# A change to a kernel

A Trainium2 kernel in raw Bass. Each change is traced through the code before it is run; then its result is given, and at the end why.

## The inputs

From the reference program:

~~~python
D_MODEL = 1024
BATCH = 1
SEQ = 256
DEPTH = 2
N_MIXERS = 2
N_META = 16
GRID_W = 64
NA_KH = 8
NA_KW = 16
NA_HEADS = 16
NA_HEAD_DIM = D_MODEL // NA_HEADS
DA_HEADS = 8
DA_HEAD_DIM = D_MODEL // (2 * DA_HEADS)
T5_BUCKETS = 32
T5_MAX_DIST = 128
Q_BLOCK = 128
D_FF = int(math.ceil(8 * D_MODEL / 3 / 128)) * 128
FFN_RES = 0.5
RMS_EPS = 1e-6
N_A_LAYERS = (DEPTH + 1) // 2
N_B_LAYERS = DEPTH // 2
DEPTH_2 = 1
CHUNK = 64
RW_HEADS = 8
RW_HEAD_DIM = 64
RW_WIDTH = RW_HEADS * RW_HEAD_DIM
RW_DECAY_LORA = 64
RW_AAA_LORA = 64
RW_GATE_LORA = 128
RW_GN_EPS = 64e-5
ML_HEADS = 4
ML_HEAD_DIM = 128
ML_WIDTH = ML_HEADS * ML_HEAD_DIM
ML_CONV = 4
ML_NORM_EPS = 1e-5
N_BRANCH = 2
PEER_HEADS = 8
PEER_KEYS = 128
PEER_EXPERTS = PEER_KEYS * PEER_KEYS
PEER_QDIM = 256
PEER_HALF = PEER_QDIM // 2
PEER_TOPK = 16
PEER_TOKEN_BLOCK = 128
RW_COLS = 3 * RW_WIDTH + RW_DECAY_LORA + RW_AAA_LORA + RW_GATE_LORA
ML_COLS = 4 * ML_WIDTH + 2 * ML_HEADS
GATE_COLS = N_BRANCH * D_MODEL
def setup_inputs(seed=0):
    out = dict(first_inputs(seed))
    for name, value in second_inputs(seed + 1).items():
        if name != "x":
            out[name + "_2"] = value
    return out
def setup_inputs(seed=0):
    import zlib
    import numpy as np
    out = dict(_drawn_inputs(seed))
    spreads = {}
    factors = {'da_subln_g': 4.03,
     'norm1_g_2': 6.213,
     'rw_a0_2': 6.694,
     'rw_k_k_2': 36.72,
     'rw_k_a_2': 5.085,
     'rw_gn_w_2': 64.0,
     'rw_gn_b_2': 64.0,
     'ml_conv_q_b_2': 200.0,
     'ml_conv_k_b_2': 200.0,
     'ml_b_i_2': 64.0,
     'ml_norm_w_2': 64.0,
     'gate_b_2': 8.0,
     'norm2_g_2': 50.24,
     'final_g_2': 21.571,
     'rw_w0_2': 4.647,
     'rw_w_up_2': 8.0,
     'ml_conv_q_w_2': 8.0,
     'ml_conv_k_w_2': 8.0,
     'ml_b_f_2': 21.501,
     'peer_w_q_2': 3.575,
     'peer_sub_keys_2': 3.46,
     'peer_u_2': 4.238,
     'peer_v_2': 3.545}
    for name, (base, spread) in spreads.items():
        noise = np.random.default_rng([zlib.crc32(name.encode()), seed]).standard_normal(out[name].shape)
        drawn = base * np.exp(spread * noise) if base else spread * noise
        out[name] = __import__('jax').numpy.asarray(drawn.astype(out[name].dtype))
    for name, factor in factors.items():
        out[name] = (out[name] * factor).astype(out[name].dtype)
    return out
~~~

## The kernel

This version passes the check below. Parts that the changes do not touch are left out, as marked.

~~~python
import math
from contextlib import ExitStack
import numpy as np
import concourse.bass as bass
from concourse import mybir
F32 = mybir.dt.float32
F32R = mybir.dt.float32r
U32 = mybir.dt.uint32
ALU = mybir.AluOpType
ACT = mybir.ActivationFunctionType
AX = mybir.AxisListType
P = 128
D = 1024
KD = D // P
SEQ = 256
META = 16
T = SEQ + META
# ... lines 18 to 25 left out
CH = 64
# ... lines 27 to 51 left out
SLOTS = 4
SLOT_COLS = 11 * P
COLUMNS = {}
_at = 0
for _name, _n in [("norm_g", 12 * 8), ("norm1_g", 8), ("norm2_g", 8), ("b_qk", 16), ("b_o", 8), ("mu", 14),
                  ("w0", 4), ("a0", 4), ("k_k", 4), ("k_a", 4), ("r_k", 4), ("cq_w", 16), ("cq_b", 4),
                  ("ck_w", 16), ("ck_b", 4), ("gate_b", 16), ("ml_w", 4), ("gn_w", 4), ("gn_b", 4),
                  ("subln", 1), ("eps", 1)]:
# ... lines 60 to 66 left out
        self.sem = sem
# ... lines 68 to 87 left out
    last, fills, first = [None] * SLOTS, [0] * SLOTS, 0
    for w in stream:
        w.first = first
        w.held = list(last)
        w.fills_before = list(fills)
# ... lines 93 to 117 left out
def program(nc, a, out, dump=None):
    dump = dump or {}
    with ExitStack() as whole:
        def sb_in(ctx, name, shape, dt=F32):
            return ctx.enter_context(nc.sbuf_tensor(name, shape, dt))
# ... lines 123 to 125 left out
        ring = sb_in(whole, "ring", [P, SLOTS, SLOT_COLS])
# ... lines 127 to 129 left out
        ones = sb_in(whole, "ones", [P, P])
        def col(name, i):
            return cols[:, COLUMNS[name][0] + i:COLUMNS[name][0] + i + 1]
        ring_full = [tally(f"ring_full_{s}") for s in range(SLOTS)]
# ... lines 134 to 137 left out
        hi_done, lo_done = tally("hi_done"), tally("lo_done")
# ... lines 139 to 143 left out
        W = {name: Weights(a[name], n) for name, n in marks.items()}
# ... lines 145 to 179 left out
        def pe_linear(pe, w, parts, rhs, kt, ntok, nbuf, bank0=0):
# ... lines 181 to 210 left out
META_BATCHES = [(0, 12), (12, 4)]
def first_block(nc, a, env):
    whole, sb_in, ps, h2, cols, W, col, ident, ones = (
        env[x] for x in ("whole", "sb_in", "ps", "h", "cols", "W", "col", "ident", "ones"))
    ring, ring_full, hi_done, lo_done, loaded = (env[x] for x in ("ring", "ring_full", "hi_done", "lo_done", "loaded"))
    V, A = nc.vector, nc.scalar
    def flags(*names):
        own.extend(nc.alloc_semaphore(name="f_" + n) for n in names)
        return own[-len(names):]
# ... lines 220 to 223 left out
    first = {name: W[name].first for name in stages}
# ... lines 225 to 232 left out
    used, taken = flags("used", "taken")
    (y_squared, y_summed, y_std, y_inv, h_new, x_hi, x_lo, h_squared, h_summed, h_std, h_inv) = flags(
        "y_squared", "y_summed", "y_std", "y_inv", "h_new", "x_hi", "x_lo", "h_squared", "h_summed", "h_std", "h_inv")
    h_raised, h_back, y_gathered, h_gathered, eps_squared = flags("h_raised", "h_back", "y_gathered", "h_gathered", "eps_squared")
    silued, producted, hidden_hi, hidden_lo = flags("silued", "producted", "hidden_hi", "hidden_lo")
    (inv_turned, inv_kept, q_scaled, scored, softened, exped, summed_up, normed, turned, turn_kept, pv_done, o_hi_done, o_lo_done) = flags(
        "inv_turned", "inv_kept", "q_scaled", "scored", "softened", "exped", "summed_up", "normed", "turned", "turn_kept", "pv_done",
        "o_hi_done", "o_lo_done")
    bias_in = flags("bias_in_0", "bias_in_1", "bias_in_2")
    meta_in, meta_zero, m_scored, m_shifted, m_exped, m_normed, m_turned, m_kept, m_pv, m_hi, m_lo = flags(
# ... lines 243 to 249 stand in the diff
        sb_in(ctx, "y_space", [P, KD, T])
        parts = [sb_in(ctx, "w_hi", [P, SLOTS, SLOT_COLS], F32R)]
        sb_in(ctx, "inv_space", [P, T])
        spare = sb_in(ctx, "spare", [P, (W_IN_PARTS_AT - (nc.sbuf_base - base)) // 4])
        x = [sb_in(ctx, f"x_{part}", [P, KD, T], F32R) for part in ("hi", "lo")]
# ... lines 255 to 257 left out
        sq = sb_in(ctx, "sq", [P, KD, T])
# ... lines 259 to 281 left out
        for part in ("hi", "lo"):
# ... lines 283 to 287 left out
        gated, silu, upped, product = (spots[name] for name in ("gated", "silu", "upped", "product"))
# ... lines 289 to 305 left out
            return t.rearrange("p (b t) -> p b t", t=P + META)[:, :, 0:P]
# ... lines 307 to 312 stand in the diff
        def ahead_of(b):
            return 3 if b in (1, 4) else 2
        def sp_program(sp):
            def item(n):
                if n >= SLOTS:
                    sp.wait_ge(lo_done.sem, n - SLOTS + 1)
                sp.dma_start(ring[:, n % SLOTS, 0:width[n]], source[n]).then_inc(ring_full[n % SLOTS].sem, 16)
            def bias_of(i, m):
                if m >= 3:
                    sp.wait_ge(softened, UNITS * i + 2 * m - 4)
                elif m == 0:
                    sp.wait_ge(used, first[("na_v", "da_v")[i]])
                nk = (176 * 2, T)[i]
                sp.dma_start(bias[:, m % 3, :, 0:nk], a[("na_bias", "da_bias")[i]][m]).then_inc(bias_in[m % 3], 16)
# ... lines 327 to 337 stand in the diff
                for i, kind in enumerate(("na", "da")):
                    ahead = n - qk_items[i]
                    if ahead == 0 and i == 0:
                        sp.wait_ge(used, first["na_v"])
# ... lines 342 to 349 left out
        def pe_program(pe):
            def products(slot, t, k, bank, ntok, rhs, start, stop):
                for n, (left, right) in enumerate(TERMS):
                    mm = nc.tensor.matmul(ps[:, bank, 0:ntok], parts[left][:, slot, t * P:(t + 1) * P], rhs[right][:, k, 0:ntok],
                                          start=start and n == 0, stop=stop and n == 2)
                return mm
# ... lines 356 to 366 left out
            def h_sum(b, k):
                pe.wait_ge(h_squared, KD * b + k + 1)
                mm = sum_of(7, sq[:, k, 0:stream(b)[1]], k == 0 and b == 0, k == KD - 1)
                if k == KD - 1:
                    mm.then_inc(h_summed, 1)
# ... lines 372 to 388 left out
            def side_by_side(n0, banks, k, ntok, rhs):
                for n, bank in enumerate(banks):
                    if k == 0:
                        pe.wait_ge(lo_done.sem, n0 + n + 1)
                    mm = products((n0 + n) % SLOTS, k, k, bank, ntok, rhs, k == 0, k == KD - 1)
                    if k == KD - 1:
                        mm.then_inc(used, 1)
            def ffn(n, b):
# ... lines 397 to 404 stand in the diff
                            pe.wait_ge(lo_done.sem, n0 + m + 1)
# ... lines 406 to 421 stand in the diff
                    whole_item(n0 + i, i % 6, ntok, x)
                    if i == 3 and b:
                        h_sum_gathered(b)
                n0, taken0 = first[f"down_{n}"], taken_before[f"down_{n}"]
# ... lines 426 to 439 left out
            def attention(i, b):
# ... lines 441 to 487 left out
                def scores(u):
# ... lines 489 to 656 left out
        def act_program(act):
            def split_hi(n):
                if n >= n_items:
                    ahead = n - n_items
                    act.wait_ge(ring_full[ahead].sem, 16 * (W["w_in"].fills_before[ahead] + 1))
                    act.wait_ge(used, first["down_3"])
                    A.activation(w_in_parts[0][:, ahead, :], ring[:, ahead, 0:D], ACT.Copy).then_inc(hi_done.sem, 1)
                    return
                act.wait_ge(ring_full[n % SLOTS].sem, 16 * (n // SLOTS + 1))
                if n >= SLOTS:
                    act.wait_ge(used, n - SLOTS + 1)
                A.activation(parts[0][:, n % SLOTS, 0:width[n]], ring[:, n % SLOTS, 0:width[n]], ACT.Copy).then_inc(hi_done.sem, 1)
# ... lines 669 to 675 left out
            def boundary(b, n_next):
                stem, ntok = stream(b)
# ... lines 678 to 684 left out
                if b in RAISED:
                    act.wait_ge(y_std, b)
                    if b == 5:
                        A.activation(to_rows(inv_h[:, 0:SEQ]), by_columns(std[:, 0:SEQ]), ACT.Square, scale=math.sqrt(EPS * D / P)).then_inc(eps_squared, 1)
                    else:
                        A.activation(inv_h[:, 0:T], std[:, 0:T], ACT.Square, scale=math.sqrt(EPS * D / P)).then_inc(eps_squared, 1)
                for k in range(KD):
                    if b:
                        act.wait_ge(h_new, KD * (b - 1) + k + 1)
# ... lines 694 to 704 stand in the diff
                act.wait_ge(h_summed, b + 1)
                if b:
                    A.activation(inv_h[:, 0:ntok], ps[:, 7, 0:ntok], ACT.Sqrt, scale=1.0 / D).then_inc(h_std, 1)
                else:
                    A.activation(inv_h[:, 0:ntok], ps[:, 7, 0:ntok], ACT.Sqrt, scale=1.0 / D, bias=eps).then_inc(h_std, 1)
# ... lines 710 to 739 left out
            def attention(i, b):
# ... lines 741 to 795 left out
                def meta_hi(batch):
                    h0, nh = META_BATCHES[batch]
# ... lines 798 to 843 left out
                n0 = first[f"{kind}_o"]
                for m in range(KD):
                    act.wait_ge(used, n0 + m + 1)
                    y_square(b + 1, m, (0, 1, 7, 2, 3, 4, 5, 0)[m], col("b_o", m) if local else None)
# ... lines 848 to 853 stand in the diff
            attention(0, 1)
# ... lines 855 to 858 left out
        def dve_program(dve):
            link = Chain(dve, Tally(v_link))
            def split_lo(n):
                if n >= n_items:
                    ahead = n - n_items
                    dve.wait_ge(hi_done.sem, n + 1)
                    dve.wait_ge(h_new, KD * 5)
                    V.tensor_tensor(w_in_parts[1][:, ahead, :], ring[:, ahead, 0:D], w_in_parts[0][:, ahead, :].bitcast(F32),
                                    ALU.subtract).then_inc(lo_done.sem, 1)
                    return
                dve.wait_ge(hi_done.sem, n + 1)
                V.tensor_tensor(parts[1][:, n % SLOTS, 0:width[n]], ring[:, n % SLOTS, 0:width[n]],
                                parts[0][:, n % SLOTS, 0:width[n]].bitcast(F32), ALU.subtract).then_inc(lo_done.sem, 1)
# ... lines 872 to 876 left out
            def lower(b, k):
                stem, ntok = stream(b)
# ... lines 879 to 901 left out
            def boundary(b, n_next):
                stem, ntok = stream(b)
# ... lines 904 to 924 left out
                def new_x(k):
                    dve.wait_ge(x_hi, KD * b + k + 1)
                    V.scalar_tensor_tensor(out=x[1][:, k, 0:ntok], in0=stem[:, k, 0:ntok], scalar=col(g_in(b)[0], g_in(b)[1] + k),
                                           in1=x[0][:, k, 0:ntok].bitcast(F32), op0=ALU.mult, op1=ALU.subtract).then_inc(x_lo, 1)
                if b:
                    new_h(0)
# ... lines 931 to 943 stand in the diff
                elif b:
                    gather_h_at_once(b)
                for n in range(n_next + 1, n_next + 1 + ahead_of(b)):
                    split_lo(n)
# ... lines 948 to 995 left out
            def attention(i, b):
# ... lines 997 to 1009 left out
                turned_at = 6 if local else 5
                for item in range(3, 8 if local else 6):
# ... lines 1012 to 1023 stand in the diff
                if local:
                    V.memset(meta_t[:, :], 0.0).then_inc(meta_zero, 1)
                else:
                    lam_rows = rows[:, ROWS_A["lambda"][0]:ROWS_A["lambda"][0] + 256].rearrange("p (a b c) -> p a b c", a=2, b=2)
                    link(V.tensor_tensor(sq[:, 0, 0:128].rearrange("p (a c) -> p a c", a=2), lam_rows[:, :, 0, :], lam_rows[:, :, 1, :], ALU.mult))
                    link(V.tensor_reduce(lam[:, 0:2], sq[:, 0, 0:128].rearrange("p (a c) -> p a c", a=2), AX.X, ALU.add))
# ... lines 1030 to 1085 left out
                def meta_shift(batch):
                    h0, nh = META_BATCHES[batch]
# ... lines 1088 to 1133 left out
                if not local:
# ... lines 1135 to 1145 left out
                    def scale_heads(quarter):
                        two = slice(2 * quarter, 2 * quarter + 2)
                        for tile in range(2):
                            part = o_tok[:, tile, 256 * quarter:256 * quarter + 256].rearrange("p (m c) -> p m c", c=P)
# ... lines 1150 to 1179 left out
                n0 = first[f"{kind}_o"]
                for m in range(KD):
                    take_y(b + 1, m, (0, 1, 7, 2, 3, 4, 5, 0)[m], 1.0, col("b_o", m) if local else None)
                    gather_y(b + 1, m)
# ... lines 1184 to 1189 stand in the diff
            ffn(1, 2)
            ffn(2, 3)
# ... lines 1192 to 1217 left out
def second_block(nc, a, out, env):
    h, stored = env["h"], env["stored"]
    dump = env["dump"]
    def save(name, src):
        if name in dump:
# ... lines 1223 to 1226 left out
                    sp.wait_ge(stored.sem, stored.at(16))
# ... lines 1228 to 1234 stand in the diff
W_IN_ORDER = [12, 13, 4, 5, 6, 7, 0, 1, 2, 3] + list(range(8, 12)) + list(range(14, Z_TILES))
N_SPLIT = 3
W_IN_PARTS_AT = 32 * 1024 + 64
# ... lines 1238 to 1262 stand in the diff
    V, A = nc.vector, nc.scalar
    w = W["w_in"]
    DV = P + 1
    AFTER, NOT_BEFORE, LEVEL, LEVEL_T, EYE = 0, 1, 2, 8, 9
    H4 = [P, 4, SEQ]
    def flags(*names):
        return [whole.enter_context(nc.semaphore("x_" + n)) for n in names]
    used, taken, x_hi, x_lo, squared, summed, rooted, inv_done, consts_in, link_v, link_a, zeroed = flags(
# ... lines 1271 to 1274 left out
    gates = sb_in(keep, "gates", [P, 16, SEQ])
    y_rw_at = nc.sbuf_base
    y_rw = [sb_in(keep, f"y_rw_{part}", H4, F32R) for part in ("hi", "lo")]
    y_ml_at = nc.sbuf_base
    y_ml = [sb_in(keep, f"y_ml_{part}", H4, F32R) for part in ("hi", "lo")]
    with ExitStack() as c:
# ... lines 1281 to 1319 left out
        state_new, state, rhs, sa = (sb_in(c, n, [P, 256]) for n in ("state_new", "state", "rw_rhs", "rw_sa"))
# ... lines 1321 to 1324 left out
        small = sb_in(c, "ml_small", [P, 16, 16])
# ... lines 1326 to 1331 stand in the diff
        k_bar, r, v = zs[:, 2:6, :], zs[:, 6:10, :], zs[:, 10:14, :]
# ... lines 1333 to 1337 left out
        mix = over("ml_mix", [P, 8, DV], ld_at)
        level_l = over("level_l", [P, NCH, 256], ldinv_at)
        ml_tok_k = over("ml_tok_k", [P, 8, P], a_at)
        so = over("ml_so", H4, kk_at)
# ... lines 1342 to 1346 left out
        scores, scores_t = over("ml_scores", [P, 8, CH], ldinv_at), over("ml_scores_t", [P, 8, CH], ldinv_at + 8 * CH * 4)
# ... lines 1348 to 1358 left out
        before, until = ld[:, :, :, 0:CH], ld[:, :, :, 1:CH + 1]
# ... lines 1360 to 1387 left out
        def pe_program(pe):
            def products(n, k, bank):
                for j, (left, right) in enumerate(TERMS):
                    mm = nc.tensor.matmul(ps[:, bank, 0:SEQ], parts[left][:, n % N_SPLIT, k * P:(k + 1) * P], x[right][:, k, :],
                                          start=(k == 0 and j == 0), stop=(k == KD - 1 and j == 2))
                return mm
            def x_sum(k):
                pe.wait_ge(squared, k + 1)
                mm = nc.tensor.matmul(ps[:, 7, 0:SEQ], ones[:, :], sq[:, k, :], start=(k == 0), stop=(k == KD - 1))
                if k == KD - 1:
                    mm.then_inc(summed, 1)
            def tile(slot):
                pe.wait_ge(lo_done.sem, w.first + slot + 1)
# ... lines 1401 to 1406 stand in the diff
                pe.wait_ge(consts_in, 16 * 9)
# ... lines 1408 to 1430 left out
            def turn(n):
# ... lines 1432 to 1614 left out
            def phase(name):
                what, *n = name.split()
                n = [int(t) for t in n]
                if what == "lora":
                    lora()
                elif what == "kk_sum":
                    kk_sum()
                elif what == "kk":
                    kk_wide()
                elif what == "turn":
                    turn(*n)
                elif what == "bonus":
                    bonus()
                elif what == "prod":
                    prod(*n)
                elif what == "inv":
                    inv_step(*n)
                elif what == "rec":
                    rec(*n)
                elif what == "gn_back":
                    gn_back()
                elif what == "if_in":
                    if_in()
                elif what == "if_cum":
                    if_cum()
                elif what == "if_wide":
                    if_wide()
                elif what == "v_turn":
                    ml_turn(ml_v, (s["shift_done"], 1), s["v_turned"])
                elif what == "k_turn":
                    ml_turn(ml_k, (s["v_kept"], 2), s["k_turned"])
                elif what == "scores":
                    qk()
                elif what == "s_turn":
                    s_turn()
                elif what == "state":
                    local(*n)
                elif what == "mix":
                    mix_in(*n)
                elif what == "ln_back":
                    ln_back()
# ... lines 1656 to 1675 left out
        def act_program(act):
            link = Chain(act, Tally(link_a))
            def split_hi(n):
                if n >= w.n:
                    return
                act.wait_ge(ring_full[n % SLOTS].sem, 16 * (w.fills_before[n % SLOTS] + n // SLOTS + 1))
                if n >= N_SPLIT:
                    act.wait_ge(used, n - N_SPLIT + 1)
                A.activation(parts[0][:, n % N_SPLIT, :], ring[:, n % SLOTS, 0:D], ACT.Copy).then_inc(hi_done.sem, 1)
# ... lines 1685 to 1729 left out
            def turn(n):
# ... lines 1731 to 1743 left out
            def rec(ch, hop):
# ... lines 1745 to 1747 left out
            def gn_mean():
                act.wait_ge(s["gn_centred"], 1)
                A.activation(t1[:, :, :], y[:, :, :], ACT.Square).then_inc(s["gn_squared"], 1)
            def gn_var():
                act.wait_ge(s["gn_var"], 1)
                A.activation(rw_small[:, 1, :], rw_small[:, 1, :], ACT.Sqrt).then_inc(s["gn_root"], 1)
            def gn_back():
# ... lines 1755 to 1758 left out
            def rw_out():
# ... lines 1760 to 1762 left out
            def silu():
# ... lines 1764 to 1766 left out
            def if_in():
# ... lines 1768 to 1771 left out
            def if_exp():
# ... lines 1773 to 1778 left out
            def v_turn():
                for n in range(2):
                    act.wait_ge(s["v_turned"], n + 1)
                    A.activation(ml_tok_v[:, 4 * n:4 * n + 4, 0:P], ps[:, 6 + n, :].rearrange("p (g v) -> p g v", g=4), ACT.Copy).then_inc(s["v_kept"], 1)
            def k_turn():
                for n in range(2):
                    act.wait_ge(s["k_turned"], n + 1)
                    A.activation(ml_tok_k[:, 4 * n:4 * n + 4, :].rearrange("p g v -> p (g v)"), ps[:, 6 + n, :], ACT.Copy, scale=float(P) ** -0.5).then_inc(s["k_kept"], 1)
# ... lines 1787 to 1795 stand in the diff
                act.wait_ge(s["ln_var"], 1)
                A.activation(tmp, tmp, ACT.Sqrt).then_inc(s["ln_root"], 1)
            def ml_out():
                for two in range(2):
                    act.wait_ge(s["ml_out"], two + 1)
                    A.activation(y_ml[0][:, 2 * two:2 * two + 2, :], so[:, 2 * two:2 * two + 2, :], ACT.Copy).then_inc(s["ml_hi"], 1)
# ... lines 1802 to 1808 left out
            def phase(name):
# ... lines 1810 to 1841 left out
                elif what == "if_exp":
                    if_exp()
                elif what == "v_turn":
                    v_turn()
                elif what == "k_turn":
# ... lines 1847 to 1852 stand in the diff
                    ln_var()
                elif what == "ml_out":
                    ml_out()
                elif what == "gates":
                    gate_sigmoid(*n)
            for k in range(KD):
                act.wait_ge(h_new, k + 1)
                A.activation(x[0][:, k, :], h[:, k, :], ACT.Copy, scale=col("norm1_g", k)).then_inc(x_hi, 1)
                A.activation(sq[:, k, :], h[:, k, :], ACT.Square).then_inc(squared, 1)
            split_hi(3)
# ... lines 1863 to 1869 stand in the diff
                    phase(name)
        def tile_mu(slot):
            return W_IN_ORDER[slot]
        def dve_program(dve):
            link = Chain(dve, Tally(link_v))
            def split_lo(n):
                if n >= w.n:
                    return
                dve.wait_ge(hi_done.sem, w.first + n + 1)
                V.tensor_tensor(parts[1][:, n % N_SPLIT, :], ring[:, n % SLOTS, 0:D], parts[0][:, n % N_SPLIT, :].bitcast(F32),
                                ALU.subtract).then_inc(lo_done.sem, 1)
# ... lines 1881 to 1994 left out
            def rec(ch, hop):
# ... lines 1996 to 2010 left out
            def gn_mean():
# ... lines 2012 to 2014 left out
                V.tensor_tensor(flat(y), flat(y), wide(mean), ALU.subtract).then_inc(s["gn_centred"], 1)
            def gn_var():
# ... lines 2017 to 2022 stand in the diff
            def rw_out():
                for two in range(2):
                    part = (slice(None), slice(2 * two, 2 * two + 2), slice(None))
# ... lines 2026 to 2031 stand in the diff
                    V.tensor_tensor(y_rw[1][part], yn[part], y_rw[0][part].bitcast(F32), ALU.subtract)
            def if_in():
# ... lines 2034 to 2037 left out
            def if_cum():
                dve.wait_ge(s["soft"], 1)
                V.scalar_tensor_tensor(out=c2(lf), in0=f_pre, scalar=0.0, in1=c2(tmp), op0=ALU.min, op1=ALU.subtract).then_inc(s["lf_ready"], 1)
            def if_wide():
# ... lines 2042 to 2046 left out
            def if_max():
# ... lines 2048 to 2059 left out
            def if_exp():
# ... lines 2061 to 2076 left out
            def k_weigh():
# ... lines 2078 to 2100 left out
            def ln_mean():
                dve.wait_ge(s["den_abs"], 1)
                link(V.tensor_tensor(den, den, floor, ALU.max))
                link(V.reciprocal(inv_den, den))
                link(V.tensor_tensor(ml_y[:, :, :], mix[:, :, 0:P], over_v(inv_den), ALU.mult))
                link(V.tensor_reduce(inv_den, ml_y[:, :, :], AX.X, ALU.add))
                link(V.tensor_scalar(inv_den, inv_den, 1.0 / P, None, ALU.mult))
                V.tensor_tensor(ml_y[:, :, :], ml_y[:, :, :], over_v(inv_den), ALU.subtract).then_inc(s["ln_centred"], 1)
            def ln_var():
# ... lines 2110 to 2115 stand in the diff
            def ml_out():
                dve.wait_ge(s["ln_back"], 1)
                dve.wait_ge(s["so_done"], 1)
                for hd in range(MH):
                    m, e = divmod(hd, 2)
                    done = V.scalar_tensor_tensor(out=so[:, hd, :], in0=ps[:, 6 + e, 256 * m:256 * m + 256], scalar=col("ml_w", hd), in1=so[:, hd, :],
# ... lines 2122 to 2127 stand in the diff
                    V.tensor_tensor(y_ml[1][part], so[part], y_ml[0][part].bitcast(F32), ALU.subtract)
            def constants():
# ... lines 2130 to 2137 left out
            def phase(name):
# ... lines 2139 to 2163 left out
                    inv_step(*n)
                elif what == "rec":
# ... lines 2166 to 2171 stand in the diff
                    rw_out()
                elif what == "if_in":
                    if_in()
                elif what == "if_cum":
                    if_cum()
# ... lines 2177 to 2212 left out
            split_lo(3)
            dve.wait_ge(rooted, 1)
# ... lines 2215 to 2227 stand in the diff
                sp_program(sp)
# ... lines 2229 to 2233 left out
                act_program(act)
            @block.vector
            def _(dve):
                dve_program(dve)
    return y_rw, y_ml, gates
PROJECT = ["P0", "P1", "P2", "A0", "P3", "P4", "A1", "P5", "P6", "A2", "P7", "B4", "A3", "B5", "B6", "B7"] + [f"Q{i}" for i in range(16)]
NEW_H = [4, 0, 1, 2, 3, 5, 6, 7]
Q_BANKS = (5, 6, 7, 0, 1, 2, 3)
def project(nc, a, env, y, gates, inputs, past_inputs):
    whole, sb_in, ps, h, W, col, ones = (env[x] for x in ("whole", "sb_in", "ps", "h", "W", "col", "ones"))
# ... lines 2244 to 2250 stand in the diff
        "used", "gated", "merged_sum", "merged_hi", "merged_lo", "h_new", "x_hi", "x_lo", "squared", "summed", "rooted", "inv_done",
        "q_taken", "tok_ready", "tok_hi")
    with ExitStack() as c:
        tok = [inputs["tok_hi"], inputs["tok_lo"]]
        iota_k, q, keys = (inputs[n] for n in ("iota_k", "queries", "sub_keys"))
        merged = [sb_in(c, f"merged_{part}", [P, KD, SEQ], F32R) for part in ("hi", "lo")]
        branch = sb_in(c, "branch", [P, 2, 2, SEQ])
        sb_in(c, "inputs_space", [P, (past_inputs - nc.sbuf_base) // 4])
        parts = [sb_in(c, f"project_{part}", [P, NB, D], F32R) for part in ("hi", "lo")]
        x = [sb_in(c, f"x_q_{part}", [P, KD, SEQ], F32R) for part in ("hi", "lo")]
        total = sb_in(c, "branch_sum", [P, 2, SEQ])
        sq = sb_in(c, "sq_q", [P, KD, SEQ])
        normed = sb_in(c, "normed", [P, KD, SEQ])
        std, inv = sb_in(c, "std_q", [P, SEQ]), sb_in(c, "inv_q", [P, SEQ])
# ... lines 2265 to 2269 left out
        def pe_program(pe):
# ... lines 2271 to 2294 left out
            def h_sum(n):
                pe.wait_ge(squared, n + 1)
                mm = nc.tensor.matmul(ps[:, 4, 0:SEQ], ones[:, :], sq[:, NEW_H[n], :], start=(n == 0), stop=(n == KD - 1))
                if n == KD - 1:
                    mm.then_inc(summed, 1)
# ... lines 2300 to 2329 left out
        def act_program(act):
            def split_hi(n):
                if n >= w.n:
                    return
                act.wait_ge(ring_full[n % SLOTS].sem, 16 * (w.fills_before[n % SLOTS] + n // SLOTS + 1))
                if n >= NB:
                    act.wait_ge(used, n - NB + 1)
                A.activation(parts[0][:, n % NB, :], ring[:, n % SLOTS, 0:D], ACT.Copy).then_inc(hi_done.sem, 1)
            def high_part(n):
                k = NEW_H[n]
                act.wait_ge(h_new, n + 1)
                A.activation(x[0][:, k, :], h[:, k, :], ACT.Copy, scale=col("norm2_g", k)).then_inc(x_hi, 1)
                A.activation(sq[:, k, :], h[:, k, :], ACT.Square).then_inc(squared, 1)
# ... lines 2343 to 2350 stand in the diff
                if kind == "P":
                    act.wait_ge(merged_sum, m + 1)
                    A.activation(merged[0][:, m, :], total[:, m % 2, :], ACT.Copy).then_inc(merged_hi, 1)
# ... lines 2354 to 2364 left out
        def dve_program(dve):
            def split_lo(n):
                if n >= w.n:
                    return
                dve.wait_ge(hi_done.sem, w.first + n + 1)
                V.tensor_tensor(parts[1][:, n % NB, :], ring[:, n % SLOTS, 0:D], parts[0][:, n % NB, :].bitcast(F32), ALU.subtract).then_inc(lo_done.sem, 1)
            def merge(m):
# ... lines 2372 to 2374 left out
                for side in range(2):
                    last = V.tensor_tensor(branch[:, m % 2, side, :], ps[:, m % 2, 256 * side:256 * side + 256], gates[:, 8 * side + m, :], ALU.mult)
# ... lines 2377 to 2384 left out
            def low_part(n):
                k = NEW_H[n]
# ... lines 2387 to 2394 stand in the diff
                dve.wait_ge(used, item + 1)
# ... lines 2396 to 2442 left out
def peer(nc, a, out, env, save, inputs, past_inputs):
    sb_in, tally, ps, h, ring, W, ident, ones = (env[x] for x in ("sb_in", "tally", "ps", "h", "ring", "W", "ident", "ones"))
    loaded, stored, v_step, mm_done, evac = (env[x] for x in ("loaded", "stored", "v_step", "mm_done", "evac"))
    ring_full, load_stage = (env[x] for x in ("ring_full", "load_stage"))
    lo_done, hi_done = env["lo_done"], env["hi_done"]
    take_hi, take_lo, pe_linear, col = (env[x] for x in ("take_hi", "take_lo", "pe_linear", "col"))
    V, A = nc.vector, nc.scalar
# ... lines 2450 to 2452 left out
    def flags(*names):
        return [tally("peer_" + n) for n in names]
    with ExitStack() as ctx:
# ... lines 2456 to 2499 left out
        with nc.Block() as block:
# ... lines 2501 to 2599 left out
            def _(dve):
# ... lines 2601 to 2605 left out
                for tb in range(2):
# ... lines 2607 to 2624 left out
                    for at, a0, rows, width in PAIR_BLOCKS:
                        shape = [P, PH, rows, width]
                        last = V.tensor_tensor(cand[:, :, at:at + rows * width].rearrange("p h (a b) -> p h a b", b=width),
# ... lines 2628 to 2660 left out
                for tb in range(2):
                    last = V.tensor_tensor(sel[:, tb, 2, :].rearrange("p (h k) -> p h k", h=PH), best[:, tb, :, :],
# ... lines 2663 to 2863 left out
    branches = [weight_tiles(i[name][0]).reshape(KD, P, 4 * P) for name in ("p_rw_2", "p_ml_2")]
# ... lines 2865 to 2902 left out
~~~

## The check

Each version is built for the chip and then run in the instruction-level simulator with its race detector on. The run must end, and the outputs must be finite and agree with the reference within bounds. A version can fail by a data race, a semaphore race, a deadlock, NaN or inf, wrong values, a read of memory that it has not written, or a refusal by the build. The simulator fills memory that was never written with NaN and refuses most reads of bytes that still belong to an earlier tile.

## Change 1, to the kernel above

~~~diff
--- before.py
+++ after.py
@@ -243,7 +243,7 @@
         "meta_in", "meta_zero", "m_scored", "m_shifted", "m_exped", "m_normed", "m_turned", "m_kept", "m_pv", "m_hi", "m_lo")
     h_in = flags("h_in_0", "h_in_1", "h_in_2", "h_in_3")
     small_in, ones_in, rows_in, v_link, lam_in, lam_out = flags("small_in", "ones_in", "rows_in", "v_link", "lam_in", "lam_out")
-    o_taken, sub_squared, sub_std, sub_scaled, o_turned, late_v = flags("o_taken", "sub_squared", "sub_std", "sub_scaled", "o_turned", "late_v")
+    o_taken, sub_squared, sub_std, sub_scaled, o_turned, late_v, warm_in = flags("o_taken", "sub_squared", "sub_std", "sub_scaled", "o_turned", "late_v", "warm_in")
     with ExitStack() as ctx:
         base = nc.sbuf_base
         y, inv_y, w_in_parts = handed_on(nc, base)
@@ -307,6 +307,8 @@
         def unit(u):
             return u // 2, u % 2
         LATE_BANKS = (6, 7, 0)
+        FIRST_SPLITS = {0: 0, 2: 1, 7: 2}
+        FIRST_TILES = ((0, (0, 1, 2)), (1, (0, 1, 2)), (0, (3, 4, 5, 6, 7)), (1, (3, 4, 5, 6, 7)), (2, range(KD)))
         EARLY_HEADS = 6
         def gathered_by(b):
             return sum(KD - 1 if n in (1, 4) else 2 for n in range(1, b + 1))
@@ -327,11 +329,12 @@
             sp.dma_start(cols[:, :], a["cols"]).then_inc(small_in, 16)
             sp.dma_start(h[:, 0:2, 0:T], a["h0"][:, 0:2, :]).then_inc(h_in[0], 16)
             item(0)
-            sp.dma_start(ones[:, :], a["ones"]).then_inc(ones_in, 16)
+            sp.dma_start(h[:, 2:4, 0:T], a["h0"][:, 2:4, :]).then_inc(h_in[1], 16)
             item(1)
-            for n in (1, 2, 3):
+            for n in (2, 3):
                 sp.dma_start(h[:, 2 * n:2 * n + 2, 0:T], a["h0"][:, 2 * n:2 * n + 2, :]).then_inc(h_in[n], 16)
             item(2)
+            sp.dma_start(ones[:, :], a["ones"]).then_inc(ones_in, 16)
             item(3)
             sp.dma_start(ident[:, :], a["ident"]).then_inc(loaded.sem, 16)
             for n in range(SLOTS, n_items):
@@ -397,8 +400,18 @@
                 ntok = tokens_of(n)
                 n0, taken0 = first[f"gate_up_{n}"], taken_before[f"gate_up_{n}"]
                 if b == 0:
+                    for m, ks in FIRST_TILES:
+                        pe.wait_ge(lo_done.sem, m + 1)
+                        for k in ks:
+                            pe.wait_ge(x_hi, k + 1)
+                            pe.wait_ge(x_lo, k + 1)
+                            mm = products(m, k, k, m, ntok, x, k == 0, k == KD - 1)
+                        if ks[-1] == KD - 1:
+                            mm.then_inc(used, 1)
                     pe.wait_ge(ones_in, 16)
-                for k in range(KD):
+                    for k in range(KD):
+                        h_sum(b, k)
+                for k in range(KD if b else 0):
                     pe.wait_ge(x_hi, KD * b + k + 1)
                     for m in range(3):
                         if k == 0:
@@ -406,16 +419,12 @@
                         for left in range(2):
                             nc.tensor.matmul(ps[:, m, 0:ntok], parts[left][:, (n0 + m) % SLOTS, k * P:(k + 1) * P], x[0][:, k, 0:ntok],
                                              start=(k == 0 and left == 0), stop=False)
-                    if k and b == 0:
-                        h_sum(b, k - 1)
                     pe.wait_ge(x_lo, KD * b + k + 1)
                     for m in range(3):
                         mm = nc.tensor.matmul(ps[:, m, 0:ntok], parts[0][:, (n0 + m) % SLOTS, k * P:(k + 1) * P], x[1][:, k, 0:ntok],
                                               start=False, stop=(k == KD - 1))
                         if k == KD - 1:
                             mm.then_inc(used, 1)
-                if b == 0:
-                    h_sum(b, KD - 1)
                 for i in range(3, 2 * KF):
                     if i >= 6:
                         pe.wait_ge(taken, taken0 + i - 5)
@@ -694,11 +703,17 @@
                     elif k % 2 == 0:
                         act.wait_ge(h_in[k // 2], 16)
                     A.activation(x[0][:, k, 0:ntok], stem[:, k, 0:ntok], ACT.Copy, scale=col(g_in(b)[0], g_in(b)[1] + k)).then_inc(x_hi, 1)
-                    if b == 0 and k in (0, 1, 2):
-                        split_hi(k)
+                    if b == 0:
+                        if k in FIRST_SPLITS:
+                            split_hi(FIRST_SPLITS[k])
+                        continue
                     A.activation(sq[:, k, 0:ntok], stem[:, k, 0:ntok], ACT.Square).then_inc(h_squared, 1)
                     if k == 3:
                         split_hi(n_next)
+                if b == 0:
+                    for k in range(KD):
+                        A.activation(sq[:, k, 0:ntok], stem[:, k, 0:ntok], ACT.Square).then_inc(h_squared, 1)
+                    split_hi(n_next)
                 if b:
                     for n in range(n_next + 1, n_next + 1 + ahead_of(b)):
                         split_hi(n)
@@ -848,6 +863,8 @@
                     if m + 1 < KD:
                         split_hi(n0 + m + 4)
                 boundary(b + 1, n0 + KD + 3)
+            act.wait_ge(warm_in, 1)
+            A.activation(spare[:, 1:2], spare[:, 0:1], ACT.Sqrt)
             act.wait_ge(small_in, 16)
             boundary(0, 3)
             ffn(0, 0)
@@ -931,13 +948,13 @@
                     new_h(1)
                 for k in range(KD):
                     new_x(k)
-                    if b == 0 and k in (0, 1, 2):
-                        split_lo(k)
+                    if b == 0 and k in FIRST_SPLITS:
+                        split_lo(FIRST_SPLITS[k])
                     if b and k + 2 < KD:
                         new_h(k + 2)
                     if b in (1, 4) and k:
                         gather_h(b, k - 1)
-                    if k == (KD - 1 if b in (2, 3, 5) else 3):
+                    if k == (KD - 1 if b in (0, 2, 3, 5) else 3):
                         split_lo(n_next)
                 if b in (1, 4):
                     gather_h(b, KD - 1)
@@ -1012,12 +1029,15 @@
                     if item == turned_at:
                         dve.wait_ge(inv_turned, i + 1)
                         V.tensor_copy(inv_tok[:, 0:3], ps[0:96, 6, 0:3]).then_inc(inv_kept, 1)
-                    split_lo(n0 + item + 4)
+                    if local or item < turned_at:
+                        split_lo(n0 + item + 4)
                     if item == turned_at:
                         dve.wait_ge(inv_kept, i + 1)
                         dve.wait_ge(rows_in, 16 * (i + 1))
                         for tile in range(3):
                             take_v(tile, 0)
+                    if not local and item == turned_at:
+                        split_lo(n0 + item + 4)
                 dve.wait_ge(used, n0 + (8 if local else 6))
                 for tile in range(3):
                     take_v(tile, 1)
@@ -1184,6 +1204,7 @@
                     if m + 1 < KD:
                         split_lo(n0 + m + 4)
                 boundary(b + 1, n0 + KD + 3)
+            V.memset(spare[:, 0:1], 1.0).then_inc(warm_in, 1)
             boundary(0, 3)
             ffn(0, 0)
             attention(0, 1)
@@ -1228,7 +1249,7 @@
             stored.advance(16)
     inputs, past_inputs = experts_inputs(nc, nc.sbuf_base)
     with ExitStack() as branches:
-        y_rw, y_ml, gates = mixers(nc, a, env, branches)
+        y_rw, y_ml, gates = mixers(nc, a, env, branches, past_inputs)
         project(nc, a, env, (y_rw, y_ml), gates, inputs, past_inputs)
     save("h2", h[:, :, 0:SEQ])
     peer(nc, a, out, env, save, inputs, past_inputs)
@@ -1238,25 +1259,27 @@
 LAST_INV_AT = KD * T * 4 + SLOTS * SLOT_COLS * 4
 EARLY_ROWS = 5
 PE_AT = {6: ["lora"], 8: ["kk_sum"], 10: ["kk"], 15: ["prod 0", "bonus"], 16: ["prod 1"], 17: ["prod 2"], 18: ["prod 3", "turn 0"],
-         19: ["turn 1"], 20: ["turn 2"], 21: ["if_in"], 23: ["if_cum"], 25: ["if_wide"], 28: ["v_turn"], 29: ["k_turn"], 31: ["scores"],
-         33: ["s_turn"], 34: ["state 0"], 35: ["state 1"], 36: ["state 2"], 37: ["mix 0"], 38: ["mix 1"], 39: ["mix 2"], 40: ["mix 3"],
-         43: ["gn_back", "ln_back"]}
+         19: ["turn 1"], 20: ["turn 2"], 21: ["if_in"], 23: ["if_cum"], 25: ["if_wide"], 28: ["v_turn"], 29: ["k_turn"], 30: ["scores"],
+         31: ["s_turn"], 32: ["state 0"], 33: ["state 1"], 34: ["state 2"], 34.5: ["mix 0"], 35: ["mix 1"], 35.5: ["mix 2"], 36: ["mix 3"],
+         38: ["gn_back"], 40: ["ln_back"]}
 ACT_AT = {3: ["lora_in"], 6: ["kk_sum", "lora"], 8: ["kk_root"], 9: ["decay"], 18: ["turn 0"], 19: ["turn 1"], 20: ["turn 2"], 21: ["if_in"],
-          22: ["silu"], 27: ["if_exp"], 28: ["v_turn"], 29: ["k_turn", "so"], 33: ["s_turn"], 39: ["gates 0 9"], 40: ["gn_mean"],
-          41: ["ln_mean", "gn_var", "ln_var"], 43: ["gn_back"], 44: ["gates 9 14", "rw_out", "ml_out"], 46: ["gates 14 16"]}
+          22: ["silu"], 27: ["if_exp"], 28: ["v_turn"], 29: ["k_turn", "so"], 31: ["s_turn"], 34: ["gn_mean"], 35: ["gn_var"], 36: ["ln_abs"],
+          37: ["ln_mean"], 38: ["ln_var", "gn_back"], 39: ["rw_out"], 40: ["gates 0 10"], 41: ["ml_out"], 44: ["gates 10 14"], 46: ["gates 14 16"]}
 DVE_AT = {4: ["constants"], 7: ["decay"], 8: ["kk_sum"], 9: ["kk_root"], 10: ["kk"], 11: ["hats_a"], 12: ["hats_b"], 13: ["hats_k"], 14: ["hats_r"],
           15: ["prod 0", "bonus"], 16: ["prod 1"], 17: ["prod 2"], 18: ["prod 3"], 21: ["if_in"], 22: ["if_cum"], 23: ["if_wide"],
-          26: ["if_max"], 27: ["if_exp"], 31: ["scores"], 32: ["k_weigh"], 34: ["state 0"], 35: ["state 1"], 36: ["state 2"],
-          37: ["mix 0"], 38: ["mix 1"], 39: ["mix 2"], 40: ["mix 3", "gn_mean"], 41: ["ln_mean", "gn_var", "ln_var"], 43: ["rw_out"], 44: ["ml_out"]}
+          26: ["if_max"], 27: ["if_exp"], 30: ["scores"], 31: ["k_weigh"], 32: ["state 0"], 33: ["state 1"], 34: ["state 2", "gn_mean"],
+          34.5: ["mix 0"], 35: ["mix 1", "gn_var"], 35.5: ["mix 2"], 36: ["mix 3", "gn_done"], 37: ["ln_mean"], 38: ["ln_var"], 39: ["ln_done", "rw_out"],
+          40: ["rw_low"], 41: ["ml_out"], 42: ["ml_low"]}
 for _n in range(11):
     for _at in (PE_AT, ACT_AT, DVE_AT):
         _at.setdefault(18 + _n, []).append(f"inv {_n}")
 for _n in range(12):
     for _at in (PE_AT, ACT_AT, DVE_AT):
-        _at.setdefault(28 + _n, []).insert(0, f"rec {_n // 3} {_n % 3}")
+        _at.setdefault(28 + _n / 2, []).insert(0, f"rec {_n // 3} {_n % 3}")
 N_SLOTS = 47
+PROJECT_AHEAD, NEXT_AT = 4, 43
 AHEAD = 5
-def mixers(nc, a, env, keep):
+def mixers(nc, a, env, keep, past_inputs):
     whole, sb_in, ps, h, cols, W, col, ident, ones = (
         env[x] for x in ("whole", "sb_in", "ps", "h", "cols", "W", "col", "ident", "ones"))
     ring, ring_full, hi_done, lo_done, load_stage = (env[x] for x in ("ring", "ring_full", "hi_done", "lo_done", "load_stage"))
@@ -1326,6 +1349,9 @@
         def over(name, shape, at, dt=F32):
             return nc.alloc_sbuf_tensor_at(name, shape, dt, offset=at)
         y_first, inv_first, parts = env["handed"]
+        w_next = W["project"]
+        next_parts = [nc.alloc_sbuf_tensor_at(f"project_ahead_{part}", [P, PROJECT_AHEAD, D], F32R, offset=past_inputs + n * PROJECT_AHEAD * D * 4)
+                      for n, part in enumerate(("hi", "lo"))]
         sq = over("sq_b", [P, KD, SEQ], base + KD * T * 4)
         lm = over("lm", [P, NCH, 2, 256], y_rw_at)
         ml_state = over("ml_state", [P, 16, DV], y_ml_at)
@@ -1401,6 +1427,9 @@
                 if slot >= AHEAD:
                     pe.wait_ge(taken, max(slot - 1, AHEAD) if slot > AHEAD + 1 else 2)
                 for k in range(KD):
+                    if k == KD // 2:
+                        for name in PE_AT.get(slot - 0.5, ()):
+                            phase(name)
                     mm = products(slot, k, bank_of(slot))
                 mm.then_inc(used, 1)
             def lora():
@@ -1787,9 +1816,10 @@
             def s_turn():
                 act.wait_ge(s["s_turned"], 1)
                 A.activation(scores_t[:, :, :].rearrange("p g t -> p (g t)"), ps[:, 7, :], ACT.Copy).then_inc(s["s_kept"], 1)
-            def ln_mean():
+            def ln_abs():
                 act.wait_ge(s["mixed"], 4)
                 A.activation(den, mix[:, :, P], ACT.Abs).then_inc(s["den_abs"], 1)
+            def ln_mean():
                 act.wait_ge(s["ln_centred"], 1)
                 A.activation(ml_tok_k[:, :, :], ml_y[:, :, :], ACT.Square).then_inc(s["ln_squared"], 1)
             def ln_var():
@@ -1847,6 +1877,8 @@
                     k_turn()
                 elif what == "s_turn":
                     s_turn()
+                elif what == "ln_abs":
+                    ln_abs()
                 elif what == "ln_mean":
                     ln_mean()
                 elif what == "ln_var":
@@ -1863,7 +1895,15 @@
             act.wait_ge(summed, 1)
             A.activation(std[:, :], ps[:, 7, 0:SEQ], ACT.Sqrt, scale=1.0 / D, bias=col("eps", 0)).then_inc(rooted, 1)
             split_hi(4)
+            def next_hi(n):
+                act.wait_ge(ring_full[n % SLOTS].sem, 16 * (w_next.fills_before[n % SLOTS] + 1))
+                act.wait_ge(used, NEXT_AT)
+                A.activation(next_parts[0][:, n, :], ring[:, n % SLOTS, 0:D], ACT.Copy).then_inc(hi_done.sem, 1)
             for slot in range(N_SLOTS):
+                for name in ACT_AT.get(slot - 0.5, ()):
+                    phase(name)
+                if 0 <= slot - NEXT_AT < PROJECT_AHEAD:
+                    next_hi(slot - NEXT_AT)
                 if slot < Z_TILES:
                     tile(slot)
                 for name in ACT_AT.get(slot, ()):
@@ -2017,6 +2057,7 @@
                 dve.wait_ge(s["gn_squared"], 1)
                 link(V.tensor_reduce(var, flat(t1), AX.X, ALU.add))
                 V.tensor_scalar(var, var, 1.0 / CH, GN_EPS, ALU.mult, ALU.add).then_inc(s["gn_var"], 1)
+            def gn_done():
                 dve.wait_ge(s["gn_root"], 1)
                 link(V.reciprocal(mean, var))
                 V.tensor_tensor(flat(y), flat(y), wide(mean), ALU.mult).then_inc(s["gn_done"], 1)
@@ -2026,6 +2067,7 @@
                     dve.wait_ge(s["gn_scaled"], 2 * two + 2)
                     link(V.tensor_tensor(yn[part], yn[part], bv[part], ALU.add))
                     V.tensor_tensor(yn[part], yn[part], g_f[part], ALU.mult).then_inc(s["rw_y"], 1)
+            def rw_low():
                 for two in range(2):
                     part = (slice(None), slice(2 * two, 2 * two + 2), slice(None))
                     dve.wait_ge(s["rw_hi"], two + 1)
@@ -2110,6 +2152,7 @@
                 dve.wait_ge(s["ln_squared"], 1)
                 link(V.tensor_reduce(inv_den, ml_tok_k[:, :, :], AX.X, ALU.add))
                 V.tensor_scalar(tmp, inv_den, 1.0 / P, LN_EPS, ALU.mult, ALU.add).then_inc(s["ln_var"], 1)
+            def ln_done():
                 dve.wait_ge(s["ln_root"], 1)
                 link(V.reciprocal(inv_den, tmp))
                 V.tensor_tensor(ml_y[:, :, :], ml_y[:, :, :], over_v(inv_den), ALU.mult).then_inc(s["ln_done"], 1)
@@ -2122,6 +2165,7 @@
                                                   op0=ALU.mult, op1=ALU.mult)
                     if e:
                         done.then_inc(s["ml_out"], 1)
+            def ml_low():
                 for two in range(2):
                     part = (slice(None), slice(2 * two, 2 * two + 2), slice(None))
                     dve.wait_ge(s["ml_hi"], two + 1)
@@ -2166,6 +2210,14 @@
                     rec(*n)
                 elif what == "gn_mean":
                     gn_mean()
+                elif what == "gn_done":
+                    gn_done()
+                elif what == "rw_low":
+                    rw_low()
+                elif what == "ln_done":
+                    ln_done()
+                elif what == "ml_low":
+                    ml_low()
                 elif what == "gn_var":
                     gn_var()
                 elif what == "rw_out":
@@ -2215,13 +2267,20 @@
             V.reciprocal(inv[:, :], std[:, :]).then_inc(inv_done, 1)
             split_lo(4)
             dve.wait_ge(inv_done, 1)
+            def next_lo(n):
+                dve.wait_ge(hi_done.sem, w_next.first + n + 1)
+                V.tensor_tensor(next_parts[1][:, n, :], ring[:, n % SLOTS, 0:D], next_parts[0][:, n, :].bitcast(F32), ALU.subtract).then_inc(lo_done.sem, 1)
             for slot in range(N_SLOTS):
+                for name in DVE_AT.get(slot - 0.5, ()):
+                    phase(name)
                 if slot < Z_TILES:
                     tile(slot)
                 for name in DVE_AT.get(slot, ()):
                     phase(name)
                 if slot >= 2:
                     split_lo(slot + N_SPLIT)
+                if 0 <= slot - NEXT_AT < PROJECT_AHEAD:
+                    next_lo(slot - NEXT_AT)
         with nc.Block() as block:
             @block.sync
             def _(sp):
@@ -2244,7 +2303,7 @@
     ring, ring_full, hi_done, lo_done, load_stage, loaded = (env[x] for x in ("ring", "ring_full", "hi_done", "lo_done", "load_stage", "loaded"))
     V, A = nc.vector, nc.scalar
     w = W["project"]
-    NB = 4
+    NB = PROJECT_AHEAD
     def flags(*names):
         return [whole.enter_context(nc.semaphore("j_" + n)) for n in names]
     used, gated, merged_sum, merged_hi, merged_lo, h_new, x_hi, x_lo, squared, summed, rooted, inv_done, q_taken, tok_ready, tok_hi = flags(
@@ -2343,8 +2402,6 @@
             def high_token(k):
                 act.wait_ge(tok_ready, k + 1)
                 A.activation(tok[0][:, k, :], normed[:, k, :], ACT.Copy).then_inc(tok_hi, 1)
-            for n in range(NB):
-                split_hi(n)
             at = 0
             for item, name in enumerate(PROJECT[:16]):
                 kind, m = name[0], int(name[1:])
@@ -2387,8 +2444,6 @@
                 dve.wait_ge(x_hi, n + 1)
                 V.scalar_tensor_tensor(out=x[1][:, k, :], in0=h[:, k, :], scalar=col("norm2_g", k), in1=x[0][:, k, :].bitcast(F32), op0=ALU.mult,
                                        op1=ALU.subtract).then_inc(x_lo, 1)
-            for n in range(NB):
-                split_lo(n)
             at = 0
             for item, name in enumerate(PROJECT[:16]):
                 kind, m = name[0], int(name[1:])
~~~

### Trace

1. The diff, hunk by hunk.
 - New flag `warm_in`; new tables `FIRST_SPLITS`, `FIRST_TILES`.
 - SP: h pair 1 comes before item 1; `ones` comes after item 2.
 - PE `ffn`, b == 0: tiles 0 to 2 in banks 0 to 2 run by `FIRST_TILES`, then the `ones` sums in bank 7.
 - ACT `boundary`, b == 0: splits after k = 0, 2, 7; squares afterwards; then `split_hi(n_next)`.
 - ACT and DVE: a warm Sqrt on `spare`. DVE `boundary`: splits follow the same table.
 - DVE `attention`: one `split_lo` moves behind `take_v` for the global case.
 - `mixers`: new `past_inputs`, denser phase tables with half slots, `next_parts` for four project tiles, and split functions `ln_abs`, `gn_done`, `rw_low`, `ln_done`, `ml_low`.
 - `project`: `NB = PROJECT_AHEAD` = 4, and the opening splits are removed.

2. Warm Sqrt: who writes `spare[:, 0:1]`? DVE memsets it with `.then_inc(warm_in, 1)`, and ACT waits `warm_in` >= 1 before reading it. Size of `spare`: y_space 8*272*4 = 8704, w_hi 4*1408*4 = 22528, inv_space 1088, sum 32320 bytes if the spaces start at `base`. `W_IN_PARTS_AT` = 32832 leaves 512 bytes, 128 columns. Columns 0 and 1 exist. Other uses of `spare` are in left-out lines.

3. First splits on ACT: x_hi 0, split 0, x_hi 1, x_hi 2, split 1, x_hi 3 to 7, split 2, eight squares, split 3. hi_done therefore counts items 0, 1, 2, 3. DVE makes new_x(0), split 0, ..., new_x(2), split 1, ..., new_x(7), split 2, and with b = 0 now in the `KD - 1` tuple, split 3. The lo_done order is the same, 0 to 3.

4. PE: does any wait need something later? Tile 0, k 0..2 needs lo_done 1 and x_lo 3. DVE gives both before split 1. Tile 1 needs lo_done 2, given at k = 2. Tile 0, k 3..7 needs x_lo 8; tile 2 needs lo_done 3. None of these waits on PE.
 `used` rises when `ks[-1] == 7`: tiles 0, 1, 2 in that order, three increments as before. `start` is set only at k == 0, n == 0 in each bank, so resuming tile 0 after tile 1 does not clear bits of bank 0; the Trainium skill's PSUM page limits that clearing to the written bank and quadrants.

5. Sums: `ones_in` is waited once, now before all eight `h_sum`. `h_squared` reaches 8 from the second ACT loop, which waits on nothing more from PE. ACT then does split 3 (ring only) and waits `h_summed`. Item 3 on PE comes after the sums and needs lo_done 4. SP issues `ones` before item 3 with no wait. The squares read h pairs whose `h_in` ACT has already waited for. This closes.

6. Attention, global: `turned_at` = 5, the loop is item 3, 4, 5. Splits n0+7 and n0+8 are issued, then take_v(tile, 0), then n0+9. Could take_v need lo_done of n0+9? The later wait is `used, n0 + 6`, so the v items that take_v needs are n0 to n0+5, all split earlier. The split order on DVE stays ascending.

7. Phase tables, half slots. `rec` goes to 28, 28.5, ..., 33.5. PE runs key 28.5 in tile 29 at k == 4; ACT and DVE run it before tile(29). Last half keys are 34.5 and 35.5, in tiles 35 and 36. No table has a half key past the tiles, so no phase is skipped on one engine.
 Could DVE wait on rec 0 1 while PE waits on tile 29? PE issues rec inside the tile before its `used`, and DVE reaches rec before taking tile 29. Rec stages before it lie in slot 28 on every engine.
 Mid-tile matmuls enter an open group. Phases already ran beside filled, untaken tile banks; printed phase banks are 6 and 7, while `bank_of` is left out.

8. The tail: gn_mean DVE 34, ACT 34; gn_var DVE 35 waits `gn_squared`, ACT 35 waits `gn_var`; ln_abs ACT 36 waits mixed 4 from DVE 36; gn_done DVE 36 waits `gn_root` from ACT 35; ln_mean DVE 37 waits `den_abs` from ACT 36; ACT 37 squares; ln_var DVE 38, ACT 38; gn_back PE 38, ACT 38; DVE 39 ln_done, rw_out; ACT 39 rw_out; DVE 40 rw_low waits `rw_hi`; PE ln_back 40; DVE ml_out 41; ACT ml_out 41; DVE ml_low 42. Every need points to an equal or earlier slot, and in equal slots the directions do not cross.
 Gates: 0..9 at ACT 40, if gates are tiles 30..45 that is tiles 30..39; 10..13 at 44; 14..15 at 46. All come after their tiles.

9. Overlays: `mix` at ld_at is written from 34.5, after rec 3 2 at 33.5. `y_rw` over `lm` is written at ACT 39, after rec. `y_ml` over `ml_state` is written at 41, after mix 3 at 36. `ml_tok_k` is overwritten by ln_mean at ACT 37, after state 2. `scores` shares ldinv_at with `level_l`; the last inv is at 28, scores at 30. gn_mean's `t1` now runs before the mixes, and the place of `t1` is left out. gn_done stands after mix 3 on DVE, so gn_back's PSUM follows the mix reads.

10. Project tiles ahead. `N_SLOTS` = 47 with the guard `slot < Z_TILES` suggests Z_TILES = 46 (14 + 16 + 16). DVE's last real `split_lo` is item 45 at slot 42; next_lo(0) is at 43. ACT's split is within its left-out `tile`; with the same distance, item 45 is at slot 42, so hi_done stays in item order before next_hi(0). Were there 47 items, item 46 would be overtaken by next_hi(0); the guard argues against that.

11. Same bytes under two names? next_parts start at past_inputs and past_inputs + 16384, each 4*1024*4 = 16384 bytes. In project `inputs_space` pads to past_inputs, then hi and lo of that size follow. Project's PE waits on lo_done, and its later splits wait `used` from n = 4. The removed splits have exact counterparts in count and order.

12. What lived there? ACT waits `used` >= 43, so PE phases through slot 41 are issued before tile 42 finishes; ACT ml_out has waited for DVE ml_out. DVE ml_low, reading `so` at kk_at, has no visible order before next_hi(0). Whether kk_at falls in that range is left out. The ring fill of the project tiles during this block also rests on the left-out SP program; `fills_before` and `held` chain across stages.

13. Ranking: no printed line yields a certain fault. The riskiest access is next_hi writing at past_inputs, held by `act.wait_ge(used, NEXT_AT)` plus ACT's place after ml_out. A race there, or with the earlier `t1`, remains possible. The forecast is a pass.

Verdict before the run: it passes the check (chance of passing: 72 in 100).

### Result

The version read memory that it had not written, or went out of bounds.

~~~text
RuntimeError: Attempt to read data for sbuf tensor project_hi (id: 126) accessed memory that's potentially conflicting with
  - project_ahead_hi_14708 (line 1353, 
~~~

## Trying a fix

The message names a read through `project_hi`, id 126, of bytes held by `project_ahead_hi`; 14708 belongs to that name and 1353 is the line that creates `next_parts`. The message is cut after it. In `mixers`, `next_hi` and `next_lo` now fill four project tiles under the names `project_ahead_*`. `project` allocates new tensors `project_hi` and `project_lo` for the same bytes, and the change removed their opening splits, so items 0 to 3 are read, likely by PE, through tensors that never wrote them. Equal addresses, found in step 11, do not carry ownership over. The repair must give writer and reader one pair of tensors: `mixers` returns `next_parts`, `project` takes them as `parts`, and its own allocations only keep the room. Restoring the splits would undo the early work. The lo half has the same slip.

~~~diff
--- before.py
+++ after.py
@@ -1250,6 +1250,6 @@
     inputs, past_inputs = experts_inputs(nc, nc.sbuf_base)
     with ExitStack() as branches:
-        y_rw, y_ml, gates = mixers(nc, a, env, branches, past_inputs)
-        project(nc, a, env, (y_rw, y_ml), gates, inputs, past_inputs)
+        y_rw, y_ml, gates, next_parts = mixers(nc, a, env, branches, past_inputs)
+        project(nc, a, env, (y_rw, y_ml), gates, inputs, past_inputs, next_parts)
     save("h2", h[:, :, 0:SEQ])
     peer(nc, a, out, env, save, inputs, past_inputs)
@@ -2295,9 +2295,9 @@
             def _(dve):
                 dve_program(dve)
-    return y_rw, y_ml, gates
+    return y_rw, y_ml, gates, next_parts
 PROJECT = ["P0", "P1", "P2", "A0", "P3", "P4", "A1", "P5", "P6", "A2", "P7", "B4", "A3", "B5", "B6", "B7"] + [f"Q{i}" for i in range(16)]
 NEW_H = [4, 0, 1, 2, 3, 5, 6, 7]
 Q_BANKS = (5, 6, 7, 0, 1, 2, 3)
-def project(nc, a, env, y, gates, inputs, past_inputs):
+def project(nc, a, env, y, gates, inputs, past_inputs, parts):
     whole, sb_in, ps, h, W, col, ones = (env[x] for x in ("whole", "sb_in", "ps", "h", "W", "col", "ones"))
     ring, ring_full, hi_done, lo_done, load_stage, loaded = (env[x] for x in ("ring", "ring_full", "hi_done", "lo_done", "load_stage", "loaded"))
@@ -2316,5 +2316,6 @@
         branch = sb_in(c, "branch", [P, 2, 2, SEQ])
         sb_in(c, "inputs_space", [P, (past_inputs - nc.sbuf_base) // 4])
-        parts = [sb_in(c, f"project_{part}", [P, NB, D], F32R) for part in ("hi", "lo")]
+        for part in ("hi", "lo"):
+            sb_in(c, f"project_{part}_space", [P, NB, D], F32R)
         x = [sb_in(c, f"x_q_{part}", [P, KD, SEQ], F32R) for part in ("hi", "lo")]
         total = sb_in(c, "branch_sum", [P, 2, SEQ])
~~~

Items 0 to 3 are then read through the tensors that `next_hi` and `next_lo` wrote, and later splits in `project` write the same tensors. Shape, dtype and offsets agree: 4 tiles of 1024 columns, 16384 bytes a half, so the space total and all semaphore counts stay. The handover follows `env["handed"]`. What remains is a fault that this read hid: a race over the early bytes or a left-out use. That lowers the chance somewhat. Chance of passing: 85 in 100.

The patched version passed the check.

The run confirms that one pair of tensors for writer and reader satisfies the check; the patched version was not run on a chip. By the printed lines the instructions, addresses and semaphore counts stay the same, so the patch quiets the check and gives up nothing of the change. The lo half was not tested alone. The line of `project` that makes the refused read is left out, so that PE makes it remains an inference. Creating the pair in `second_block` and passing it to both functions would also give writer and reader one pair; that form was not run.

## Why change 1 failed

The stated check decides this case: it refuses a read of bytes that still belong to an earlier tile, and it goes by the tensor that wrote them. Before the change, the opening `split_hi(n)` and `split_lo(n)` of `project` wrote items 0 to 3 through its own `parts`, so the writer and the reader shared one pair of tensors.

A chip goes by address, so the values would be the same with either pair. Only the checker objects, and the repair gives the data one owner; the chip case is not run.

The trace in hindsight. Step 11 went wrong. It asked "Same bytes under two names?", computed the 16384 bytes correctly, and closed with "The removed splits have exact counterparts in count and order." Equal addresses were taken to be enough, though the stated check asks who owns the bytes. The kernel's existing hand-over, `y_first, inv_first, parts = env["handed"]`, passes tensor objects on; nothing passed `next_parts`.

The same step's "Project's PE waits on lo_done" rests on lines not printed.

Step 13's "no printed line yields a certain fault" falls with step 11, because the printed lines held both allocations of the bytes and the removed writes; only the read itself is left out. Step 13 also kept open a race of `next_hi` against the earlier use of its bytes, which step 12 tied to `ml_low`, or one over the earlier `t1`. The repair leaves those lines unchanged and the patched version passes, so the simulator found none. The sums in step 2 hold, 32320 bytes among them.

To carry over. When a change moves a buffer's first writes into an earlier phase, check that the later reads use the same tensor object; for this checker, a second allocation at the same address does not own bytes that were written only through the first.
